# Mixed attention, convolution and gated feed-forward network over 256 tokens

A Trainium2 kernel in Tile, and a series of changes to it. Each change is traced through the code, then its result is given.

The kernel keeps 256 tokens of width 1024 in two SBUF tiles `x[tb]` and runs feed-forward, attention, pooling and convolution stages that each add their result to `x` in `tail`. Weights stream through `wrp` by DMA, are split into high and low F32R parts in `whp`, and feed matmuls; the sums of all matmuls lie in the PSUM pools `psb` and `psz`. Python generators driven by `co`, `at`, `poll` and `need` decide the order in which PE instructions are written, and PE follows that order through `manual_schedule`. Scratch tiles rotate through the 18 slots of `slp`, and Tile generates the semaphores for every dependency between engines and DMAs.

## The inputs

The reference program's inputs, by name, type and shape:

~~~text
x: float32 [1, 256, 1024]
positions: int32 [1, 256]
ffn1_norm: float32 [1, 1024]
ffn1_w_gate: float32 [1, 1024, 2816]
ffn1_w_up: float32 [1, 1024, 2816]
ffn1_w_down: float32 [1, 2816, 1024]
mix_norm: float32 [1, 1024]
w_in: float32 [1, 1024, 5120]
b_gate: float32 [1, 2048]
w_branch_moba: float32 [1, 512, 1024]
w_branch_sb: float32 [1, 512, 1024]
w_out: float32 [1, 1024, 1024]
ffn2_norm: float32 [1, 1024]
ffn2_w_gate: float32 [1, 1024, 2816]
ffn2_w_up: float32 [1, 1024, 2816]
ffn2_w_down: float32 [1, 2816, 1024]
final_norm: float32 [1024]
mem_2: float32 [1, 256, 1024]
g_mix_2: float32 [2, 1024]
g_xa_2: float32 [2, 1024]
g_mem_2: float32 [2, 1024]
xa_wq_2: float32 [2, 1024, 512]
xa_wkv_2: float32 [2, 1024, 1024]
xa_wo_2: float32 [2, 512, 1024]
xa_gq_2: float32 [2, 128]
xa_gk_2: float32 [2, 128]
g_ffn_2: float32 [2, 1024]
w_gate_2: float32 [2, 1024, 2816]
w_up_2: float32 [2, 1024, 2816]
w_down_2: float32 [2, 2816, 1024]
e_w_in_2: float32 [1, 1024, 2568]
e_b_f_2: float32 [1, 8]
e_g_v_2: float32 [1, 512]
e_w_s_2: float32 [1, 4, 128, 128]
e_b_s_2: float32 [1, 4, 128]
e_g_qn_2: float32 [1, 64]
e_g_kn_2: float32 [1, 64]
e_w_out_2: float32 [1, 1024, 1024]
o_w_in_2: float32 [1, 1024, 2048]
o_w_pool_2: float32 [1, 4, 128, 128]
o_s_pool_2: float32 [1, 512]
o_conv_w_2: float32 [1, 3, 512]
o_w_out_2: float32 [1, 1024, 1024]
~~~

## The kernel

This version passes the check below. Parts that the changes do not touch are left out, as marked.

~~~python
import heapq
import math
from contextlib import ExitStack
import numpy as np
import concourse.bass as bass
import concourse.tile as tile
from concourse import mybir
from concourse._compat import with_exitstack
F32 = mybir.dt.float32
F32R = mybir.dt.float32r
I32 = mybir.dt.int32
AF = mybir.ActivationFunctionType
ALU = mybir.AluOpType
AX = mybir.AxisListType
NEG = -(2.0 ** 100)
EPS = 1e-6
NR, NH, NS, NX = 3, 5, 18, 6
OFF, NSPL, OFFM = 100, 4, 50
NWARM, D_HOLD = 16, 4500.0
P_SB, P_MO, P_FX = 5000.0, 5200.0, 2800.0
D_NORM, D_MEM, D_SB1, D_SB2, D_ROPE, D_SM1, D_SM2, D_FIN = 3400.0, 8000.0, 3600.0, 2200.0, 3500.0, 3200.0, 1600.0, 2000.0
D_GV, P_GV = 6500.0, 1500.0
D_CU1, D_N2, D_N1, D_V, D_FF, D_GM2, D_SC, D_GM, P_MEM = 2000.0, 4200.0, 3000.0, 1800.0, 3500.0, 4000.0, 1.0, 8000.0, 1000.0
D_KC, D_QC, D_AUG, D_U1, D_U2, D_CUM = 5000.0, 5500.0, 6000.0, 5000.0, 1400.0, 3000.0
SW = 528
VEC_ROWS = {}
# ... lines 27 to 31 left out
NVEC = _r
C_ID, C_MN, C_MT, C_GE, C_LE, C_ONE, C_FR, NCST = 0, 128, 384, 640, 768, 896, 1024, 1032
C_B0, C_B1, C_BX, NBAND = 0, 512, 1024, 1088
TRACE = None
CUR = ['']
def _constants():
    i = np.arange(128)
    c = np.zeros((128, NCST), np.float32)
    c[:, C_ID:C_ID + 128] = np.eye(128)
    for r in range(2):
        c[:, C_MN + r * 128:C_MN + (r + 1) * 128] = np.where(i[None, :] > i[:, None], NEG, 0.0)
        c[:, C_MT + r * 128:C_MT + (r + 1) * 128] = np.where(i[:, None] >= i[None, :], NEG, 0.0)
    c[:, C_GE:C_GE + 128] = i[:, None] >= i[None, :]
    c[:, C_LE:C_LE + 128] = i[:, None] <= i[None, :]
    c[:, C_ONE:C_ONE + 128] = 1.0
    c[:, C_FR:C_FR + 8] = (np.float32(500000.0) ** (-np.arange(8, dtype=np.float32) * np.float32(2.0) / np.float32(16)))[None]
    return c
def _bands():
    i = np.arange(128)
    c = np.zeros((128, NBAND), np.float32)
    s, t = i[:, None], i[None, :]
    for g, w in enumerate((2, 4, 8, 16)):
        inside = (s <= t) & (s > t - w)
        cnt = np.minimum(t + 1, w)
        c[:, C_B0 + g * 128:C_B0 + (g + 1) * 128] = inside / cnt - (s == t)
        c[:, C_B1 + g * 128:C_B1 + (g + 1) * 128] = inside / float(w) - (s == t)
        tt = np.arange(16)[None, :] + 128
        c[:, C_BX + g * 16:C_BX + (g + 1) * 16] = (s > tt - w) / float(w)
    return c
@with_exitstack
def tile_net(ctx: ExitStack, tc: tile.TileContext, I: dict, out: bass.AP):
    nc = tc.nc
    act, dve, pool, pe = nc.scalar, nc.vector, nc.gpsimd, nc.tensor
    cst = ctx.enter_context(tc.tile_pool(name="cst", bufs=1))
    wrp = ctx.enter_context(tc.tile_pool(name="wr", bufs=NR))
    whp = ctx.enter_context(tc.tile_pool(name="wh", bufs=NH))
    xp = ctx.enter_context(tc.tile_pool(name="xp", bufs=NX))
    slp = ctx.enter_context(tc.tile_pool(name="sl", bufs=NS))
    smp = ctx.enter_context(tc.tile_pool(name="sm", bufs=24))
    psb = ctx.enter_context(tc.tile_pool(name="psb", bufs=5, space=bass.MemoryType.PSUM))
    psz = ctx.enter_context(tc.tile_pool(name="psz", bufs=3, space=bass.MemoryType.PSUM))
    def S(name="s"):
        return slp.tile([128, SW], F32, tag="s", name=name)
    def SR(name="r"):
        t = slp.tile([128, SW], F32, tag="s", name=name)
        return t.bitcast(F32R)[:, 0:512].rearrange("p (a t) -> p a t", a=2)
    def X4(name="x4"):
        return xp.tile([128, 4, 2, 256], F32R, tag="x", name=name)
    def sm(name="m"):
        return smp.tile([128, 16], F32, tag="m", name=name)
    def PS(name="b"):
        return psb.tile([128, 512], F32, tag="b", name=name)
    def PZ(name="z"):
        return psz.tile([128, 512], F32, tag="z", name=name)
    clock, seq, events = [0.0], [0], []
    def at(delay, fn):
        seq[0] += 1
        heapq.heappush(events, (clock[0] + delay, seq[0], fn))
    def fire():
        due, _, fn = heapq.heappop(events)
        clock[0] = max(clock[0], due)
        fn()
    def poll():
        while events and events[0][0] <= clock[0]:
            fire()
    def co(gen, delay=0.0):
        tok = [False]
        def step():
            try:
                d = next(gen)
            except StopIteration:
                tok[0] = True
                return
            at(d, step)
# ... lines 106 to 110 left out
    def need(*toks):
        for t in toks:
            while not t[0]:
                fire()
    def mm(o, l, r, start=True, stop=True):
        n = 1
        for d in r.shape[1:]:
            n *= d
        clock[0] += n / 2.4 * (1 if n >= 256 and r.dtype == F32R else 4)
        i = pe.matmul(o, l, r, start=start, stop=stop)
        if TRACE is not None:
            import sys as _s
            f = _s._getframe(1)
            TRACE[i.ins.name] = (f.f_code.co_name, f.f_lineno, CUR[0])
    def tbs(tb):
        return slice(tb * 128, tb * 128 + 128)
    ctx.enter_context(tc.manual_schedule(engines={mybir.EngineType.PE}))
    def XF(name="xf"):
        return xp.tile([128, 2048], F32, tag="x", name=name)
    plan = []
    def plan_cols(key, w, cols, kb=8):
        n = 2048 // kb
        for c in cols:
            plan.append((key, w[:, c * n:(c + 1) * n].rearrange("(k p) c -> p k c", p=128), kb))
    def plan_rows(key, w, order=None):
        for r in order or range(w.shape[0] // 256):
            plan.append((key, w[r * 256:(r + 1) * 256, :].rearrange("(k p) c -> p k c", p=128), 2))
    def plan_ffn(key, wg, wu, wd):
        for p in range(11):
            plan_cols(key + "g", wg, [p])
            plan_cols(key + "u", wu, [p])
        plan_rows(key + "d", wd)
    EORDER = [2, 3, 0, 1]
# ... lines 144 to 154 left out
    for l in range(2):
        if l == 0:
# ... lines 157 to 162 left out
            plan_rows("ewout", I["e_w_out_2"][0], EORDER)
        else:
            w = I["o_w_in_2"][0]
            plan_cols("zc", w, [0, 1])
# ... lines 167 to 175 left out
        plan_ffn(f"s{l}", I["w_gate_2"][l], I["w_up_2"][l], I["w_down_2"][l])
    st = {"load": 0, "split": 0, "get": 0, "done": 0}
    raw, split = {}, {}
    def load_next():
        i = st["load"]
        if i >= len(plan):
            return
        st["load"] += 1
        key, ap, kb = plan[i]
        t = wrp.tile([128, 2048], F32, tag="w", name=f"w_{key}{i}")
        d = t.rearrange("p (k c) -> p k c", k=kb)
        if i:
            nc.sync.dma_start(d, ap)
        else:
            nc.sync.dma_start(d[:, 0:4, :], ap[:, 0:4, :])
            nc.sync.dma_start(x[1], xin[1])
            nc.sync.dma_start(d[:, 4:8, :], ap[:, 4:8, :])
        raw[i] = t
    def split_next():
        i = st["split"]
        if i >= len(plan):
            return
        st["split"] += 1
        key, ap, kb = plan[i]
        t = raw.pop(i)
        hl = whp.tile([128, 2, 2048], F32R, tag="h", name=f"h_{key}{i}")
# ... lines 202 to 204 left out
        for c in range(NSPL):
            s = slice(c * (2048 // NSPL), (c + 1) * (2048 // NSPL))
            act.activation(hi[:, s], t[:, s], AF.Copy)
            dve.tensor_sub(lo[:, s], t[:, s], hi[:, s].bitcast(F32))
        tc.cur_priority = p0
        split[i] = (hi.rearrange("p (k c) -> p k c", k=kb), lo.rearrange("p (k c) -> p k c", k=kb))
    def get(key):
        i = st["get"]
        assert plan[i][0] == key, (plan[i][0], key)
        while st["split"] <= i:
            fire()
        st["get"] += 1
        CUR[0] = f"{key}{i}"
        return split.pop(i)
    def done(n=1):
        for _ in range(n):
            st["done"] += 1
            while st["split"] < min(st["done"] + NH, st["load"]):
                split_next()
                load_next()
    def mm_ws(o, W, jj, aT, m=128):
        hi, lo = W
        nk = hi.shape[1]
        cs = slice(jj * m, jj * m + m)
        for k in range(nk):
            xh, xl = aT(k)[:, 0, :], aT(k)[:, 1, :]
            mm(o, hi[:, k, cs], xh, k == 0, False)
            mm(o, hi[:, k, cs], xl, False, False)
            mm(o, lo[:, k, cs], xh, False, k == nk - 1)
            poll()
    def mm_nat(o, W, aT, tb):
        hi, lo = W
        nk = hi.shape[1]
        for k in range(nk):
            xh, xl = aT(k)[:, 0, tbs(tb)], aT(k)[:, 1, tbs(tb)]
            mm(o, xh, hi[:, k, :], k == 0, False)
            mm(o, xh, lo[:, k, :], False, False)
            mm(o, xl, hi[:, k, :], False, k == nk - 1)
            poll()
    def mm_rows(acc, W, kk, a, tb, n, first, last):
        hi, lo = W
        ah, al = a[:, 0, tbs(tb)], a[:, 1, tbs(tb)]
        ns = slice(n * 512, (n + 1) * 512)
        mm(acc, ah, hi[:, kk, ns], first, False)
        mm(acc, ah, lo[:, kk, ns], False, False)
        mm(acc, al, hi[:, kk, ns], False, last)
        poll()
    def nat_skew(key, aT, toks):
        W = [get(key), get(key)]
        bk = [PS("pn"), PS("pn")]
        for tb in range(2):
            need(toks[tb])
            for i in range(2):
                mm_nat(bk[tb][:, i * 256:(i + 1) * 256], W[i], aT, tb)
            if tb == 1:
                done(2)
            yield bk[tb]
    def nat_piece(key, aT):
        W = get(key)
        bk = PS("pn")
        for tb in range(2):
            mm_nat(bk[:, tb * 256:(tb + 1) * 256], W, aT, tb)
        done()
        return bk
    def ws_piece(key, aT):
        W = get(key)
        bk = PS("pw")
        for jj in range(2):
            mm_ws(bk[:, jj * 256:jj * 256 + 256], W, jj, aT)
        done()
        return bk
    def tail(W, aT, accs, started, coef, post, atoks=None):
        n = len(W)
        toks = []
        order = [(h, i) for i in range(n) for h in range(2)] if atoks else [(h, i) for h in range(2) for i in range(n)]
        for tb in range(2):
            for h, i in order:
                if atoks:
                    need(atoks[tb][i])
                for kk in range(2):
                    mm_rows(accs[tb][h], W[i], kk, aT(2 * i + kk), tb, h, not started and i == 0 and kk == 0,
                            i == n - 1 and kk == 1)
                if i == n - 1:
                    s = slice(h * 512, (h + 1) * 512)
                    with tc.high_priority():
                        if coef == 1.0:
                            dve.tensor_add(x[tb][:, s], accs[tb][h], x[tb][:, s])
                        else:
                            dve.scalar_tensor_tensor(x[tb][:, s], accs[tb][h], coef, x[tb][:, s], ALU.mult, ALU.add)
            toks.append(co(post(tb)))
        nxt["tok"] = toks
        if "stt" in nxt:
            a, b = nxt["sqr"], nxt["stt"]
            def held():
                with tc.issue_after(a.ins), tc.issue_after(b.ins):
                    done(n)
            at(D_HOLD, held)
        else:
            done(n)
    def out_proj(key, n, aT, post, atoks=None, mid=()):
        accs = [[PS("acc"), PS("acc")] for _ in range(2)]
        W = [get(key), get(key)]
        if n == 4:
            for tb in range(2):
                for i in range(2):
                    for kk in range(2):
                        for h in range(2):
                            mm_rows(accs[tb][h], W[i], kk, aT(2 * i + kk), tb, h, i == 0 and kk == 0, False)
                    if tb == 1:
                        done()
            need(*mid)
            W = [get(key), get(key)]
            tail(W, lambda k: aT(4 + k), accs, True, 1.0, post)
        else:
            tail(W, aT, accs, False, 1.0, post, atoks)
    x = [cst.tile([128, 1024], F32, name=f"x{tb}") for tb in range(2)]
    xin = I["x"].rearrange("o (b p) d -> (o b) p d", p=128)
    act.preload_act_table_set("silu_and_others")
    ck = cst.tile([128, NCST], F32, name="ck")
    for i in range(2):
        nc.sync.dma_start(x[0][:, i * 512:(i + 1) * 512], xin[0][:, i * 512:(i + 1) * 512])
    nc.sync.dma_start(ck[:, 0:128], I["cst"][:, 0:128])
    def bcast(dst, src, n):
        nc.sync.dma_start(dst, src.rearrange("(o n) -> o n", o=1).broadcast_to([128, n]))
    def gains(src):
        g = [S("g")[:, 0:512], S("g")[:, 0:512]]
        for i in range(2):
            bcast(g[i], src[i * 512:(i + 1) * 512], 512)
        return g
    g1 = gains(I["ffn1_norm"][0])
    for _ in range(NR):
        load_next()
    vec = cst.tile([128, NVEC], F32, name="vec")
    pos_i = cst.tile([128, 2], I32, name="pos_i")
    def late_loads():
        nc.sync.dma_start(ck[:, 128:NCST], I["cst"][:, 128:NCST])
        nc.sync.dma_start(vec, I["vec"])
        nc.gpsimd.dma_start(pos_i, I["positions"].rearrange("o (b p) -> (o p) b", p=128))
    ident = ck[:, C_ID:C_ID + 128]
    cr = cst.tile([128, 640], F32R, name="cr")
    mhalf = cst.tile([128, 16], F32, name="mhalf")
    dve.memset(mhalf, -0.5)
    def col(name, i=0):
        r, c = VEC_ROWS[name]
        return vec[:, r + i:r + i + 1]
    def transposes(t, srcs, rows=128):
        clock[0] += 107.0 * len(srcs)
        for i, a in enumerate(srcs):
            pe.transpose(t[0:rows, i * 128:(i + 1) * 128], a, ident)
    def row_rstd(halves, junk):
        ss, v, r = sm("ss"), sm("v"), sm("rs")
        for i in range(2):
            nxt["sqr"] = act.activation(junk[i], halves[i], AF.Square, accum_out=ss[:, i:i + 1])
        dve.tensor_scalar(v[:, 0:1], ss[:, 0:1], 1.0 / 1024, EPS, ALU.mult, ALU.add)
        dve.scalar_tensor_tensor(v[:, 1:2], ss[:, 1:2], 1.0 / 1024, v[:, 0:1], ALU.mult, ALU.add)
        pool.tensor_tensor(r[:, 0:1], v[:, 1:2], mhalf[:, 0:1], ALU.pow)
        return r[:, 0:1]
    warm = cst.tile([128, 128], F32, name="warm")
    dve.memset(warm, 0.0)
    wps = PZ("warm")
    for _ in range(NWARM):
        pe.matmul(wps[:, 0:128], warm, warm, start=True, stop=True)
    def halves_of(t):
        return [t[:, 0:512], t[:, 512:1024]]
    def split_to(hi, lo, src, scale=None):
        if scale is None:
            act.activation(hi, src, AF.Copy)
            dve.tensor_sub(lo, src, hi.bitcast(F32))
        else:
            act.activation(hi, src, AF.Copy, scale=scale)
            dve.scalar_tensor_tensor(lo, src, scale, hi.bitcast(F32), ALU.mult, ALU.subtract)
    def blocks(t, a=4):
        return t.rearrange("p (k t) -> p k t", k=a)
    def norm_T(src, g, dst, tb, r=None, lat=None):
        xs = [S("xs")[:, 0:512], S("xs")[:, 0:512]]
        with tc.high_priority():
            if r is None:
                r = row_rstd(src, xs)
            for i in range(2):
                nxt["stt"] = dve.scalar_tensor_tensor(xs[i], src[i], r, g[i], ALU.mult, ALU.mult)
        yield lat or D_NORM
        for i in range(2):
            with tc.high_priority():
                t = PZ("t")
                transposes(t, [xs[i][:, tbs(k)] for k in range(4)])
                split_to(dst[i][:, :, 0, tbs(tb)], dst[i][:, :, 1, tbs(tb)], blocks(t))
            yield 100
    def kview(tiles):
        return lambda k: tiles[k // 4][:, k % 4]
    nxt = {}
    def norm_post(src):
        g = gains(src)
        def post(tb):
            if tb == 0:
                nxt["xT"] = [X4("xT"), X4("xT")]
            return norm_T(halves_of(x[tb]), g, nxt["xT"], tb)
        return post
    def ffn(key, coef, mk_post):
        aT = kview(nxt["xT"])
        hx = [X4("hT"), X4("hT")]
        hs = {}
        def hT(j):
            return hx[j // 4][:, j % 4] if j < 8 else hs[j]
        W = [get(key + "g"), get(key + "u")]
        toks, ftok = nxt["tok"], []
        def first(bk, tb):
            a = S("a")
            act.activation(a[:, 0:256], bk[:, 0:256], AF.Silu)
            dve.tensor_tensor(a[:, 256:512], a[:, 0:256], bk[:, 256:512], ALU.mult)
            yield D_FF
            t = PZ("t")
            transposes(t, [a[:, 256:384], a[:, 384:512]])
            split_to(hx[0][:, 0:2, 0, tbs(tb)], hx[0][:, 0:2, 1, tbs(tb)], blocks(t[:, 0:256], 2))
        bks = [PS("gu"), PS("gu")]
        for a, tb in ((0, 0), (0, 1), (1, 0), (1, 1)) if key == "f1" else ((0, 0), (1, 0), (0, 1), (1, 1)):
            need(toks[tb])
            mm_nat(bks[tb][:, a * 256:(a + 1) * 256], W[a], aT, tb)
            if a == 1:
                ftok.append(co(first(bks[tb], tb)))
        done(2)
        for p in range(1, 11):
            W = [get(key + "g"), get(key + "u")]
            for jj in range(2):
                j = 2 * p + jj
                bk = PS("gu")
                for i in range(2):
                    mm_ws(bk[:, i * 256:(i + 1) * 256], W[i], jj, aT)
                a = S("a")
                act.activation(a[:, 0:256], bk[:, 0:256], AF.Silu)
                dve.tensor_tensor(a[:, 256:512], a[:, 0:256], bk[:, 256:512], ALU.mult)
                if j >= 8:
                    hs[j] = SR("hT")
                split_to(hT(j)[:, 0, :], hT(j)[:, 1, :], a[:, 256:512])
            done(2)
        need(*ftok)
        acc = [[PS("acc"), PS("acc")] for _ in range(2)]
        for p in range(8):
            W = get(key + "d")
            for kk in range(2):
                for tb in range(2):
                    for n in range(2):
                        mm_rows(acc[tb][n], W, kk, hT(2 * p + kk), tb, n, p == 0 and kk == 0, False)
            done()
            if p == 4:
                post = mk_post()
        W = [get(key + "d") for _ in range(3)]
        tail(W, lambda k: hT(16 + k), acc, True, coef, post)
    nxt["xT"] = [X4("xT"), X4("xT")]
    nxt["tok"] = [co(norm_T(halves_of(x[0]), g1, nxt["xT"], 0, None, 1.0))]
    h0 = nxt["sqr"], nxt["stt"]
    nxt["tok"].append(co(norm_T(halves_of(x[1]), g1, nxt["xT"], 1, None, D_N1)))
    with tc.issue_after(h0[0].ins), tc.issue_after(h0[1].ins):
        split_next()
    load_next()
    with tc.issue_after(nxt["sqr"].ins), tc.issue_after(nxt["stt"].ins):
        split_next()
    load_next()
    for _ in range(NH - 2):
        split_next()
        load_next()
    at(10000.0, late_loads)
    ffn("f1", 0.5, lambda: norm_post(I["mix_norm"][0]))
    dve.tensor_copy(cr, ck[:, 0:640])
    identR, mnR, mtR = cr[:, 0:128], cr[:, C_MN:C_MN + 256], cr[:, C_MT:C_MT + 256]
    cc = cst.tile([128, 2, 4, 16], F32, name="cc")
    sn = cst.tile([128, 2, 4, 16], F32, name="sn")
    hb = cst.tile([128, 16], F32, name="hb")
    def tables():
        pf = sm("pf")
        dve.tensor_copy(pf[:, 0:2], pos_i)
        c1 = 6.28125
        rest = 2 * math.pi - c1
        c2 = float((np.array([rest], np.float32).view(np.uint32) & np.uint32(0xFFFFF000)).view(np.float32)[0])
        c3 = float(np.float32(rest - c2))
        pi_f = float(np.nextafter(np.float32(math.pi), np.float32(0)))
        for tb in range(2):
            an, kf, r, s2 = sm("an")[:, 0:8], sm("kf")[:, 0:8], sm("r")[:, 0:8], sm("s2")
            dve.tensor_scalar(an, ck[:, C_FR:C_FR + 8], pf[:, tb:tb + 1], None, ALU.mult)
            dve.tensor_scalar(kf, an, 1.0 / (2 * math.pi), None, ALU.mult)
            dve.tensor_scalar(kf, kf, 12582912.0, None, ALU.add)
            dve.tensor_scalar(kf, kf, -12582912.0, None, ALU.add)
            dve.scalar_tensor_tensor(r, kf, -c1, an, ALU.mult, ALU.add)
            dve.scalar_tensor_tensor(r, kf, -c2, r, ALU.mult, ALU.add)
            dve.scalar_tensor_tensor(r, kf, -c3, r, ALU.mult, ALU.add)
# ... lines 489 to 492 left out
            for h in range(4):
                for o in (0, 8):
                    dve.tensor_scalar(cc[:, tb, h, o:o + 8], s2[:, 0:8], -2.0, 1.0, ALU.mult, ALU.add)
                    dve.tensor_scalar(sn[:, tb, h, o:o + 8], s2[:, 8:16], 1.0 if o else -1.0, None, ALU.mult)
        r0 = VEC_ROWS["b_gate"][0]
        dve.tensor_scalar(hb, vec[:, r0:r0 + 16], 0.5, None, ALU.mult)
    tables()
    aT = kview(nxt["xT"])
    def to_yT(src, yT, tb):
        t = PZ("t")
        transposes(t, [src[:, tbs(k)] for k in range(4)])
        split_to(yT[:, :, 0, tbs(tb)], yT[:, :, 1, tbs(tb)], blocks(t))
    def after(toks, gen):
        while not all(t[0] for t in toks):
            yield 300.0
        yield from gen
    def pair(t, pr):
        return t[pr // 2][:, (pr % 2) * 256:(pr % 2) * 256 + 256]
    vb = [S("vb"), S("vb")]
    for tb, bk in enumerate(nat_skew("sbv", aT, nxt["tok"])):
        act.activation(vb[tb][:, 0:512], bk, AF.Copy)
    qb, kb_ = [S("qb"), S("qb")], [S("kb"), S("kb")]
    for dst, sc in ((qb, 0.125), (kb_, 1.0)):
        for p in range(2):
            bk = ws_piece("sbqk", aT)
            last = act.activation(dst[p][:, 0:512], bk, AF.Copy, scale=sc)
    def sb_head(h, ob):
        pr, r = h // 2, (h % 2) * 64
        q, k = pair(qb, pr)[r:r + 64], pair(kb_, pr)[r:r + 64]
        z = PZ("z")
        mm(z[:, 0:256], identR, mtR, True, False)
        mm(z[:, 0:128], k[:, 0:128], q[:, 0:128], False, False)
        mm(z[:, 128:256], k[:, 128:256], q[:, 128:256], False, True)
        mm(z[:, 256:384], k[:, 0:128], q[:, 128:256])
        zs, a = S("zs")[:, 0:384], S("a")[:, 0:384]
        act.activation(a, z[:, 0:384], AF.Abs)
        dve.tensor_copy(zs, z[:, 0:384])
        act.activation(a, a, AF.Exp, scale=-1.0)
        act.activation(a, a, AF.Ln, bias=1.0)
        dve.scalar_tensor_tensor(a, zs, 0.0, a, ALU.max, ALU.add)
        yield D_SB1
        c = PZ("c")
        ge, one = ck[:, C_GE:C_GE + 128], ck[:, C_ONE:C_ONE + 128]
        mm(c[:, 0:256], ge, a[:, 0:256])
        mm(c[:, 256:384], ge, a[:, 256:384], True, False)
        mm(c[:, 256:384], one, a[:, 128:256], False, True)
        dve.tensor_sub(zs, zs, c[:, 0:384])
        act.activation(zs, zs, AF.Exp)
        yield D_SB2
        hs = slice(h * 64, h * 64 + 64)
        mm(ob[0][:, hs], zs[:, 0:128], vb[0][:, hs])
        mm(ob[1][:, hs], zs[:, 256:384], vb[0][:, hs], True, False)
        mm(ob[1][:, hs], zs[:, 128:256], vb[1][:, hs], False, True)
    ybT = X4("ybT")
    def sb_finish(ob):
        ys = [S("yn")[:, 0:512] for _ in range(2)]
        for tb in range(2):
            act.activation(ys[tb], ob[tb], AF.Copy)
        yield 1500.0
        for tb in range(2):
            to_yT(ys[tb], ybT, tb)
    with tc.issue_after(last.ins):
        act.preload_act_table_set("natural_log_exp_and_others")
    ob = [PS("ob"), PS("ob")]
    sbt = [co(sb_head(h, ob), 1200.0 + P_SB * h) for h in range(8)]
    sbt.append(co(after(list(sbt), sb_finish(ob))))
    def rope_T(bk, dst):
        qr = S("qr")[:, 0:512]
        act.activation(qr, bk, AF.Copy)
        b3, q3 = bk.rearrange("p (h d) -> p h d", d=64), qr.rearrange("p (h d) -> p h d", d=64)
        t1 = S("rt")
        ta = t1[:, 0:128].rearrange("p (h d) -> p h d", d=16)
        tb_ = t1[:, 128:256].rearrange("p (h d) -> p h d", d=16)
        c_, s_ = cc.rearrange("p b h d -> p (b h) d"), sn.rearrange("p b h d -> p (b h) d")
        dve.tensor_tensor(ta, b3[:, :, 0:16], c_, ALU.mult)
        dve.tensor_tensor(tb_[:, :, 0:8], b3[:, :, 8:16], s_[:, :, 0:8], ALU.mult)
        dve.tensor_tensor(tb_[:, :, 8:16], b3[:, :, 0:8], s_[:, :, 8:16], ALU.mult)
        dve.tensor_add(q3[:, :, 0:16], ta, tb_)
        yield D_ROPE
        t = PZ("t")
        transposes(t, [qr[:, tb * 256 + pr * 128:tb * 256 + pr * 128 + 128] for pr in range(2) for tb in range(2)])
        act.activation(dst[:, 0:512], t, AF.Copy)
    qa, ka = [S("qa"), S("qa")], [S("ka"), S("ka")]
    rtok = []
# ... lines 577 to 580 left out
    for p in range(2):
        act.activation(va[p].rearrange("p b c -> p (b c)"), nat_piece("moba", aT), AF.Copy)
    def softmax_head(h, q, k, v, scale, sums, ob):
        z = PZ("z")
        mm(z[:, 0:256], identR, mnR, True, False)
        mm(z[:, 0:128], q[:, 0:128], k[:, 0:128], False, False)
        mm(z[:, 128:256], q[:, 128:256], k[:, 128:256], False, True)
        mm(z[:, 256:384], q[:, 128:256], k[:, 0:128])
        m = sm("mx")
# ... lines 590 to 600 left out
        pt = S("pt")
        act.activation(pt[:, 0:384], t[:, 0:384], AF.Copy)
        yield D_SM2
        hs = slice(h * 64, h * 64 + 64)
        mm(ob[0][:, hs], pt[:, 0:128], v(h, 0))
        mm(ob[1][:, hs], pt[:, 256:384], v(h, 0), True, False)
        mm(ob[1][:, hs], pt[:, 128:256], v(h, 1), False, True)
    def softmax_finish(sums, yT, ob):
        rc = sm("rc")
        dve.reciprocal(rc, sums)
        ys = [S("yn")[:, 0:512] for _ in range(2)]
        for tb in range(2):
            dve.tensor_tensor(ys[tb].rearrange("p (h d) -> p h d", d=64),
                              ob[tb].rearrange("p (h d) -> p h d", d=64),
                              rc[:, tb * 8:tb * 8 + 8].rearrange("p (h o) -> p h o", o=1).to_broadcast([128, 8, 64]),
                              ALU.mult)
        yield D_FIN
        for tb in range(2):
            to_yT(ys[tb], yT, tb)
    yaT = X4("yaT")
    sums = sm("sums")
    ob = [PS("ob"), PS("ob")]
    def moba(h):
        r = (h % 2) * 64
        return softmax_head(h, pair(qa, h // 2)[r:r + 64], pair(ka, h // 2)[r:r + 64],
                            lambda h, tb: va[h // 4][:, tb, (h % 4) * 64:(h % 4) * 64 + 64], 0.125, sums, ob)
    need(*sbt[:8])
    need(*rtok)
    mt = [co(moba(h), 1.0 + P_MO * h) for h in range(8)]
    mt.append(co(after(list(mt), softmax_finish(sums, yaT, ob))))
    gx = [XF("gt"), XF("gt")]
    gt = [gx[p // 4][:, (p % 4) * 512:(p % 4) * 512 + 512] for p in range(8)]
# ... lines 633 to 640 left out
    for c in range(2):
        W = [get("bra"), get("brb")]
        for jj in range(4):
            j = c * 4 + jj
            bk = PS("br")
            mm_ws(bk[:, 0:256], W[0], jj, lambda k: yaT[:, k])
            mm_ws(bk[:, 256:512], W[1], jj, lambda k: ybT[:, k])
            a = S("ma")
            o = (j % 2) * 256
            dve.scalar_tensor_tensor(a[:, 0:256], gt[j // 2][:, o:o + 256], 1.0, bk[:, 0:256], ALU.add, ALU.mult)
            dve.scalar_tensor_tensor(a[:, 256:512], gt[4 + j // 2][:, o:o + 256], 1.0, bk[:, 256:512], ALU.add, ALU.mult)
            dve.tensor_add(a[:, 0:256], a[:, 0:256], a[:, 256:512])
            split_to(mT[c][:, jj, 0, :], mT[c][:, jj, 1, :], a[:, 0:256], 0.5)
        done(2)
    out_proj("wout", 4, kview(mT), norm_post(I["ffn2_norm"][0]))
    def mk_post_first():
        fg = gains(I["final_norm"])
        gm = gains(I["g_mix_2"][0])
        def post(tb):
# ... lines 660 to 665 left out
            with tc.high_priority():
# ... lines 667 to 674 left out
                dve.scalar_tensor_tensor(v[:, 1:2], ss[:, 3:4], 1.0 / 1024, v[:, 4:5], ALU.mult, ALU.add)
                pool.tensor_tensor(r[:, 0:2], v[:, 0:2], mhalf[:, 0:2], ALU.pow)
            gen = norm_T(xg, gm, nxt["xT"], tb, r[:, 1:2], D_N2)
            yield next(gen)
# ... lines 679 to 693 left out
        def scale(mb):
            p0 = tc.cur_priority
            tc.cur_priority = p0 + OFFM
            j = S("j")[:, 0:512]
            r = row_rstd(msl[mb], [j, j])
            for i in range(2):
                dve.scalar_tensor_tensor(msl[mb][i], msl[mb][i], r, g[i], ALU.mult, ALU.mult)
            tc.cur_priority = p0
        def turn(mb, dst):
            for i in range(2):
                t = PZ("t")
                transposes(t, [msl[mb][i][:, tbs(k)] for k in range(4)])
                split_to(dst[i][:, :, 0, tbs(mb)], dst[i][:, :, 1, tbs(mb)], blocks(t))
                yield P_MEM
        def go():
            dst = [X4("mT"), X4("mT")]
            nxt["mtok"] = [co(turn(mb, dst), 1.0 + 2 * P_MEM * mb) for mb in range(2)]
            nxt["mT"] = kview(dst)
        return scale, go
    def head_norm(src, dst, nh, hd):
        sq = S("sq")[:, 0:512]
        nxt["sq"] = act.activation(sq, src, AF.Square)
        ss, v, r = sm("ss")[:, 0:nh], sm("v")[:, 0:nh], sm("rs")[:, 0:nh]
        dve.reduce_sum(ss, sq.rearrange("p (h d) -> p h d", d=hd), axis=AX.X)
        dve.tensor_scalar(v, ss, 1.0 / hd, EPS, ALU.mult, ALU.add)
        pool.tensor_tensor(r, v, mhalf[:, 0:nh], ALU.pow)
        dve.tensor_tensor(dst, src.rearrange("p (h d) -> p h d", d=hd),
                          r.rearrange("p (h o) -> p h o", o=1).to_broadcast([128, nh, hd]), ALU.mult)
# ... lines 722 to 728 left out
        def k_chain(p, bk):
            n = S("xn")[:, 0:512]
            head_norm(bk, n.rearrange("p (h d) -> p h d", d=128), 4, 128)
            yield D_KC
            t = PZ("t")
            transposes(t, [n[:, (mb * 2 + i) * 128:(mb * 2 + i + 1) * 128] for i in range(2) for mb in range(2)])
            act.activation(kT[p][:, 0:512], t, AF.Copy, scale=gk)
            yield 900.0
        def q_chain(tb, bk):
            n = S("xn")[:, 0:512]
            head_norm(bk, n.rearrange("p (h d) -> p h d", d=128), 4, 128)
            yield D_QC
            t = PZ("t")
            transposes(t, [n[:, tbs(k)] for k in range(4)])
            for i in range(2):
                d3 = blocks(qT[i][:, 0:512], 2)[:, :, tbs(tb)]
                act.activation(d3, blocks(t[:, i * 256:(i + 1) * 256], 2), AF.Copy, scale=gq)
            yield 1000.0
# ... lines 747 to 797 left out
    def even():
# ... lines 799 to 869 left out
        atok = []
        for key, isq, g, dst in (("fq", True, gq[:, 0:1], qT), ("fk", False, gk, kT)):
            for p in range(2):
                atok.append(co(aug(p, nat_piece(key, aT), isq, g, dst)))
        sums = sm("sums")
        ybT, yaT = X4("ybT"), X4("yaT")
        ob = [PS("ob"), PS("ob")]
        def fox(h):
            return softmax_head(h, qT[h // 2][0:66, (h % 2) * 256:(h % 2) * 256 + 256],
                                kT[h // 2][0:66, (h % 2) * 256:(h % 2) * 256 + 256],
                                lambda h, tb: fv[tb][:, h * 64:h * 64 + 64], 1.0, sums, ob)
        turn = [0]
        def head(h):
            while not (atok[h // 4][0] and atok[2 + h // 4][0] and turn[0] == h):
                yield 200.0
            def nxt_turn():
                turn[0] = h + 1
            at(P_FX, nxt_turn)
            yield from fox(h)
        pool.memset(ws[64:128, :, 0:64], 0.0)
        scale_mem, go_mem = mem_T(0)
        ft = [co(head(h), 1.0 + h) for h in range(8)]
        ft.append(co(after(list(ft), softmax_finish(sums, ybT, ob))))
        gv, ut = [S("gv")[:, 0:512] for _ in range(2)], [S("ut")[:, 0:512] for _ in range(2)]
        for p in range(2):
            act.activation(gv[p], nat_piece("gv", aT), AF.Copy)
            at(D_SC, lambda p=p: scale_mem(p))
        for p in range(2):
            act.activation(ut[p], ws_piece("gu", aT), AF.Copy)
        need(*ft[:8])
        with tc.issue_after(nxt["exp"].ins):
            for t in gv + ut:
                act.activation(t, t, AF.Gelu_apprx_tanh)
        def gmlp(p):
# ... lines 904 to 911 left out
            for i in range(2):
                g = p * 2 + i
                s = slice(i * 256, i * 256 + 256)
                dve.scalar_tensor_tensor(blocks(t[:, s], 2), blocks(b[:, s], 2), col("e_g_v_2", g),
                                         bsb[:, tbs(g)].rearrange("p (o t) -> p o t", o=1).to_broadcast([128, 2, 128]),
                                         ALU.mult, ALU.add)
            dve.tensor_tensor(t, t, ut[p], ALU.mult)
            split_to(yaT[:, 2 * p:2 * p + 2, 0, :], yaT[:, 2 * p:2 * p + 2, 1, :], blocks(t, 2))
            yield 2500.0
        gtok = [co(gmlp(p)) for p in range(2)]
        need(*ft)
        at(D_GM, go_mem)
        y = kview([ybT, yaT])
        post = norm_post(I["g_xa_2"][0])
        out_proj("ewout", 4, y, post, None, gtok)
    def odd():
        aT = kview(nxt["xT"])
        wp = S("wp")[:, 0:512].rearrange("p (g d) -> p g d", g=4)
        nc.sync.dma_start(wp, I["o_w_pool_2"][0].rearrange("g c d -> c g d"))
        bd = [S("bd")[:, 0:512], S("bd")[:, 0:512], S("bd")[:, 0:64]]
        for t, o, n in zip(bd, (C_B0, C_B1, C_BX), (512, 512, 64)):
            nc.sync.dma_start(t, I["bands"][:, o:o + n])
        zc = [S("zc")[:, 0:512] for _ in range(2)]
        for tb, bk in enumerate(nat_skew("zc", aT, nxt["tok"])):
            act.activation(zc[tb], bk, AF.Copy)
        ycT, ydT = X4("ycT"), X4("ydT")
        def pools(gp):
            yield 1500.0 + 2500.0 * gp
            b = PZ("pl")
            for i in range(2):
# ... lines 942 to 944 left out
                mm(b[:, o:o + 128], zc[0][:, tbs(g)], b0)
                mm(b[:, o + 128:o + 144], zc[1][:, tbs(g)], b1[:, 0:16], True, False)
                mm(b[:, o + 128:o + 144], zc[0][:, tbs(g)], bx, False, True)
                mm(b[:, o + 144:o + 256], zc[1][:, tbs(g)], b1[:, 16:128])
            pt = S("plT")[:, 0:512]
            act.activation(pt, b, AF.Copy)
            yield 1500.0
            b2 = PZ("pl2")
            for i in range(2):
                mm(b2[:, i * 256:i * 256 + 256], wp[:, gp * 2 + i, :], pt[:, i * 256:i * 256 + 256])
            for i in range(2):
                g = gp * 2 + i
                split_to(ycT[:, g, 0, :], ycT[:, g, 1, :], b2[:, i * 256:i * 256 + 256], col("o_s_pool_2", g))
        ptok = [co(pools(gp)) for gp in range(2)]
        hd = [S("hd")[:, 0:512] for _ in range(2)]
        for p in range(2):
            act.activation(hd[p], ws_piece("hd", aT), AF.Copy)
        xg = [S("xg").rearrange("p (a t) -> p a t", a=2) for _ in range(2)]
        cv = [S("cv")[:, 0:512] for _ in range(2)]
        for p in range(2):
            pool.memset(xg[p][:, :, 0:2], 0.0)
            b = ws_piece("gc", aT)
            dve.tensor_tensor(xg[p][:, :, 2:258], blocks(b, 2), blocks(hd[p], 2), ALU.mult)
            for jj in range(2):
                j = 2 * p + jj
                c = cv[p][:, jj * 256:jj * 256 + 256]
                dve.tensor_scalar(c, xg[p][:, jj, 0:256], col("o_conv_w_2", j), None, ALU.mult)
                dve.scalar_tensor_tensor(c, xg[p][:, jj, 1:257], col("o_conv_w_2", 4 + j), c, ALU.mult, ALU.add)
                dve.scalar_tensor_tensor(c, xg[p][:, jj, 2:258], col("o_conv_w_2", 8 + j), c, ALU.mult, ALU.add)
        scale_mem, go_mem = mem_T(1)
        for mb in range(2):
            scale_mem(mb)
        for p in range(2):
            W = get("gb")
            for jj in range(2):
                b = PS("pg")
                mm_ws(b[:, 0:256], W, jj, aT)
                t = S("yd")[:, 0:256]
                dve.tensor_tensor(t, b[:, 0:256], cv[p][:, jj * 256:jj * 256 + 256], ALU.mult)
                split_to(ydT[:, 2 * p + jj, 0, :], ydT[:, 2 * p + jj, 1, :], t)
            done()
        need(*ptok)
        at(D_GM2, go_mem)
        out_proj("owout", 4, kview([ycT, ydT]), norm_post(I["g_xa_2"][1]))
    def last_post(tb):
        nc.sync.dma_start(out.rearrange("o (b p) d -> (o b) p d", p=128)[tb], x[tb])
        yield 1.0
    even()
    xattn(0, lambda: norm_post(I["g_ffn_2"][0]))
    ffn("s0", 1.0, lambda: norm_post(I["g_mix_2"][1]))
    odd()
    xattn(1, lambda: norm_post(I["g_ffn_2"][1]))
    ffn("s1", 1.0, lambda: last_post)
    assert st["get"] == len(plan)
_DIRECT = ["x", "positions", "ffn1_norm", "mix_norm", "ffn2_norm", "g_mix_2", "g_xa_2", "g_mem_2", "g_ffn_2", "ffn1_w_gate", "ffn1_w_up", "ffn1_w_down", "w_in", "w_branch_moba", "w_branch_sb", "w_out",
           "ffn2_w_gate", "ffn2_w_up", "ffn2_w_down", "final_norm", "mem_2", "xa_wq_2", "xa_wkv_2", "xa_wo_2",
           "w_gate_2", "w_up_2", "w_down_2", "e_w_in_2", "e_b_f_2", "e_b_s_2", "e_w_out_2", "o_w_in_2",
           "o_w_pool_2", "o_w_out_2"]
def _arrays(inputs):
    a = {n: np.ascontiguousarray(inputs[n]) for n in _DIRECT}
    rows = []
    for n, (r, c) in VEC_ROWS.items():
        v = np.asarray(inputs[n]).reshape(-1)
        if n in ("e_g_qn_2", "e_g_kn_2"):
            v = np.concatenate([v, np.ones(64, np.float32)])
        rows.append(v.reshape(c, 128))
    a["vec"] = np.ascontiguousarray(np.concatenate(rows).T)
    a["wsT"] = np.ascontiguousarray(np.asarray(inputs["e_w_s_2"])[0].transpose(0, 2, 1))
    a["cst"] = _constants()
    a["bands"] = _bands()
    return a
def kernel(**inputs):
    import concourse.bacc as bacc
    from concourse.bass_utils import run_bass_kernel_spmd
    nc = bacc.Bacc("TRN2", target_bir_lowering=False, num_devices=1)
    arrays = {f"in_{n}_dram": a for n, a in _arrays(inputs).items()}
    I = {n[3:-5]: nc.dram_tensor(n, a.shape, mybir.dt.from_np(a.dtype), kind="ExternalInput").ap()
         for n, a in arrays.items()}
    out = nc.dram_tensor("out_0_dram", (1, 256, 1024), F32, kind="ExternalOutput").ap()
    with tile.TileContext(nc) as tc:
        tile_net(tc, I, out)
    r = run_bass_kernel_spmd(nc, [arrays], core_ids=[0])
    return r.results[0]["out_0_dram"]
~~~

## The check

Each version is built for the chip and then run in the instruction-level simulator with its race detector on. The run must end, and the outputs must be finite and agree with the reference within bounds. A version can fail by a data race (a PSUM bank conflict among them), a semaphore race, a deadlock, NaN or inf, wrong values, a read of memory that it has not written, or a refusal by the build. The simulator fills memory that was never written with NaN and refuses most reads of bytes that still belong to an earlier tile. Tile gives a tile its slot at its first write; tiles of one tag take their slots in the order in which the code first writes them, while other ready work may be reordered; a deadlock over slots is found when the kernel is built.

## Change 1, to the kernel above

~~~diff
--- before.py
+++ after.py
@@ -275,6 +275,7 @@
         return bk
     def tail(W, aT, accs, started, coef, post, atoks=None):
         n = len(W)
+        o = out.rearrange("o (b p) d -> (o b) p d", p=128) if st["get"] == len(plan) else None
         toks = []
         order = [(h, i) for i in range(n) for h in range(2)] if atoks else [(h, i) for h in range(2) for i in range(n)]
         for tb in range(2):
@@ -284,7 +285,13 @@
                 for kk in range(2):
                     mm_rows(accs[tb][h], W[i], kk, aT(2 * i + kk), tb, h, not started and i == 0 and kk == 0,
                             i == n - 1 and kk == 1)
-                if i == n - 1:
+                if i == n - 1 and o is not None:
+                    m = 2 if tb and h else 1
+                    for c in range(m):
+                        s = slice(h * 512 + c * (512 // m), h * 512 + (c + 1) * (512 // m))
+                        dve.tensor_add(x[tb][:, s], accs[tb][h][:, s.start - h * 512:s.stop - h * 512], x[tb][:, s])
+                        (nc.scalar if c else nc.sync).dma_start(o[tb][:, s], x[tb][:, s])
+                elif i == n - 1:
                     s = slice(h * 512, (h + 1) * 512)
                     with tc.high_priority():
                         if coef == 1.0:
@@ -341,7 +348,7 @@
         nc.sync.dma_start(vec, I["vec"])
         nc.gpsimd.dma_start(pos_i, I["positions"].rearrange("o (b p) -> (o p) b", p=128))
     ident = ck[:, C_ID:C_ID + 128]
-    cr = cst.tile([128, 640], F32R, name="cr")
+    cr = cst.tile([128, 896], F32R, name="cr")
     mhalf = cst.tile([128, 16], F32, name="mhalf")
     dve.memset(mhalf, -0.5)
     def col(name, i=0):
@@ -359,7 +366,7 @@
         dve.scalar_tensor_tensor(v[:, 1:2], ss[:, 1:2], 1.0 / 1024, v[:, 0:1], ALU.mult, ALU.add)
         pool.tensor_tensor(r[:, 0:1], v[:, 1:2], mhalf[:, 0:1], ALU.pow)
         return r[:, 0:1]
-    warm = cst.tile([128, 128], F32, name="warm")
+    warm = S("warm")[:, 0:128]
     dve.memset(warm, 0.0)
     wps = PZ("warm")
     for _ in range(NWARM):
@@ -464,7 +471,9 @@
         load_next()
     at(10000.0, late_loads)
     ffn("f1", 0.5, lambda: norm_post(I["mix_norm"][0]))
-    dve.tensor_copy(cr, ck[:, 0:640])
+    dve.tensor_copy(cr[:, 0:768], ck[:, 0:768])
+    dve.tensor_copy(cr[:, 768:896], ck[:, C_ONE:C_ONE + 128])
+    geR, oneR = cr[:, C_GE:C_GE + 128], cr[:, 768:896]
     identR, mnR, mtR = cr[:, 0:128], cr[:, C_MN:C_MN + 256], cr[:, C_MT:C_MT + 256]
     cc = cst.tile([128, 2, 4, 16], F32, name="cc")
     sn = cst.tile([128, 2, 4, 16], F32, name="sn")
@@ -520,37 +529,38 @@
         pr, r = h // 2, (h % 2) * 64
         q, k = pair(qb, pr)[r:r + 64], pair(kb_, pr)[r:r + 64]
         z = PZ("z")
-        mm(z[:, 0:256], identR, mtR, True, False)
+        mm(z[:, 0:512].rearrange("p (a t) -> p a t", t=256)[:, :, 0:128], identR, blocks(mtR, 2), True, False)
         mm(z[:, 0:128], k[:, 0:128], q[:, 0:128], False, False)
-        mm(z[:, 128:256], k[:, 128:256], q[:, 128:256], False, True)
-        mm(z[:, 256:384], k[:, 0:128], q[:, 128:256])
+        mm(z[:, 256:384], k[:, 128:256], q[:, 128:256], False, True)
+        mm(z[:, 128:256], k[:, 0:128], q[:, 128:256])
         zs, a = S("zs")[:, 0:384], S("a")[:, 0:384]
+        ah, al = S("ah").bitcast(F32R)[:, 0:512], S("al").bitcast(F32R)[:, 0:512]
+        for t in (ah, al):
+            pool.memset(t[:, 384:512].bitcast(F32), 0.0)
         act.activation(a, z[:, 0:384], AF.Abs)
         dve.tensor_copy(zs, z[:, 0:384])
         act.activation(a, a, AF.Exp, scale=-1.0)
         act.activation(a, a, AF.Ln, bias=1.0)
         dve.scalar_tensor_tensor(a, zs, 0.0, a, ALU.max, ALU.add)
+        split_to(ah[:, 0:384], al[:, 0:384], a)
         yield D_SB1
         c = PZ("c")
-        ge, one = ck[:, C_GE:C_GE + 128], ck[:, C_ONE:C_ONE + 128]
-        mm(c[:, 0:256], ge, a[:, 0:256])
-        mm(c[:, 256:384], ge, a[:, 256:384], True, False)
-        mm(c[:, 256:384], one, a[:, 128:256], False, True)
+        mm(c[:, 0:384], geR, ah[:, 0:384], True, False)
+        mm(c[:, 0:384], geR, al[:, 0:384], False, False)
+        mm(c[:, 128:384], oneR, ah[:, 256:512], False, False)
+        mm(c[:, 128:384], oneR, al[:, 256:512], False, True)
         dve.tensor_sub(zs, zs, c[:, 0:384])
         act.activation(zs, zs, AF.Exp)
         yield D_SB2
         hs = slice(h * 64, h * 64 + 64)
-        mm(ob[0][:, hs], zs[:, 0:128], vb[0][:, hs])
-        mm(ob[1][:, hs], zs[:, 256:384], vb[0][:, hs], True, False)
-        mm(ob[1][:, hs], zs[:, 128:256], vb[1][:, hs], False, True)
+        o = pair(ob, pr)[r:r + 64]
+        mm(o, vb[0][:, hs], zs[:, 0:256], True, False)
+        mm(o[:, 128:256], vb[1][:, hs], zs[:, 256:384], False, True)
     ybT = X4("ybT")
     def sb_finish(ob):
-        ys = [S("yn")[:, 0:512] for _ in range(2)]
-        for tb in range(2):
-            act.activation(ys[tb], ob[tb], AF.Copy)
-        yield 1500.0
-        for tb in range(2):
-            to_yT(ys[tb], ybT, tb)
+        for i in range(2):
+            split_to(ybT[:, 2 * i:2 * i + 2, 0, :], ybT[:, 2 * i:2 * i + 2, 1, :], blocks(ob[i], 2))
+        yield 1.0
     with tc.issue_after(last.ins):
         act.preload_act_table_set("natural_log_exp_and_others")
     ob = [PS("ob"), PS("ob")]
@@ -987,7 +997,6 @@
         at(D_GM2, go_mem)
         out_proj("owout", 4, kview([ycT, ydT]), norm_post(I["g_xa_2"][1]))
     def last_post(tb):
-        nc.sync.dma_start(out.rearrange("o (b p) d -> (o b) p d", p=128)[tb], x[tb])
         yield 1.0
     even()
     xattn(0, lambda: norm_post(I["g_ffn_2"][0]))
~~~

The change stores `out` from the last `tail` by column pieces instead of from `last_post`, takes `warm` from `slp`, and reworks `sb_head` with reordered score blocks, split F32R sums and a transposed `ob`. Two things are to be checked: whether every matmul in `sb_head` reads and accumulates the blocks that the new column order of `z` puts there, and whether the pieces stored in `tail` cover `out` with final sums.

The mask matmul starts `z` and writes columns 0:128 and 256:384. Keys 0 with queries 0 and keys 1 with queries 1 add there with start False; keys 0 with queries 1 then fill 128:256 with start True. The Trainium skill's page "PSUM — Partial Sum Buffer" says such a start clears written bits, not data. `geR` sums 0:384 of `ah` and `al`, and `oneR` adds their columns 256:512, the keys-1 block and 128 zeroed columns, into `c[:, 128:384]`, so `oneR` adds a keys-1 sum to the cross block alone. `vb[0]` takes `zs[:, 0:256]`, and `vb[1]` adds `zs[:, 256:384]` for queries 1. Every block is read where it lies.

`ffn` makes its last three `get` calls before `tail`, so `o` is set in the final `tail` alone. Each add follows the stop matmul at `i == n - 1`. The pieces are 0:512 and 512:1024 for `tb` 0, then 0:512, 512:768 and 768:1024 for `tb` 1. Each store reads what its add wrote, a dependency that Tile guards, so all 256 rows receive final sums.

Verdict: it passes the check.

Result: the version passed the check.

## Change 2, to the kernel above

~~~diff
--- before.py
+++ after.py
@@ -359,7 +359,7 @@
         dve.scalar_tensor_tensor(v[:, 1:2], ss[:, 1:2], 1.0 / 1024, v[:, 0:1], ALU.mult, ALU.add)
         pool.tensor_tensor(r[:, 0:1], v[:, 1:2], mhalf[:, 0:1], ALU.pow)
         return r[:, 0:1]
-    warm = cst.tile([128, 128], F32, name="warm")
+    warm = S("warm")[:, 0:128]
     dve.memset(warm, 0.0)
     wps = PZ("warm")
     for _ in range(NWARM):
~~~

The change takes `warm` as the first 128 columns of an `slp` tile with tag "s" instead of as a tile of its own in `cst`. Two things are to be checked: whether the slot that `warm` takes among the `NS` slots is released so that later "s" tiles can be written, and whether `dve.memset` covers every byte of `warm` that the warm-up matmuls read.

`gains(I["ffn1_norm"][0])` writes two "s" tiles first, so `warm` is the third of 18. Its accessors are one `dve.memset` and the 16 matmuls of the `NWARM` loop. These matmuls are written ahead of every transpose and stage matmul, so PE reaches them first, and they need only the memset and `wps`, the first tile in a pool of three "z" slots. None of them waits on a later "s" tile. Tile releases a slot once all accessors have finished, so this one comes free without help from later work and can close no circle of waiting tiles. A later tile in the slot is ordered behind that release.

The name `warm` is the slice of columns 0:128 over 128 partitions, which is 512 bytes per partition. `dve.memset(warm, 0.0)` receives exactly this slice, and `pe.matmul(wps[:, 0:128], warm, warm, start=True, stop=True)` uses the same slice for both operands. The other 400 columns of the 528 are neither written nor read, so no matmul meets unwritten bytes.

Verdict: it passes the check.

Result: the version passed the check.

## Change 3, to the kernel above

~~~diff
--- before.py
+++ after.py
@@ -520,11 +520,14 @@
         pr, r = h // 2, (h % 2) * 64
         q, k = pair(qb, pr)[r:r + 64], pair(kb_, pr)[r:r + 64]
         z = PZ("z")
-        mm(z[:, 0:256], identR, mtR, True, False)
+        mm(z[:, 0:512].rearrange("p (a t) -> p a t", t=256)[:, :, 0:128], identR, blocks(mtR, 2), True, False)
         mm(z[:, 0:128], k[:, 0:128], q[:, 0:128], False, False)
-        mm(z[:, 128:256], k[:, 128:256], q[:, 128:256], False, True)
-        mm(z[:, 256:384], k[:, 0:128], q[:, 128:256])
+        mm(z[:, 256:384], k[:, 128:256], q[:, 128:256], False, True)
+        mm(z[:, 128:256], k[:, 0:128], q[:, 128:256])
         zs, a = S("zs")[:, 0:384], S("a")[:, 0:384]
+        ah, al = S("ah").bitcast(F32R)[:, 0:512], S("al").bitcast(F32R)[:, 0:512]
+        for t in (ah, al):
+            pool.memset(t[:, 384:512].bitcast(F32), 0.0)
         act.activation(a, z[:, 0:384], AF.Abs)
         dve.tensor_copy(zs, z[:, 0:384])
         act.activation(a, a, AF.Exp, scale=-1.0)
~~~

The change moves the score blocks of `z` in `sb_head` to a new column order, with the mask written to two separate blocks, and adds tiles `ah` and `al` whose last 128 columns are zeroed. Two things are to be checked: whether the matmuls into `c` and `ob` take each block from the columns where `z` now holds it, and whether the slots of `ah` and `al` are released.

After the diff, `z` holds keys 0 with queries 0 in columns 0:128, keys 0 with queries 1 in 128:256, and keys 1 with queries 1 in 256:384. The elementwise lines keep that order in `a` and `zs`. The later matmuls still assume the last two blocks the other way round. `c[:, 256:384]` takes `ge` times `a[:, 256:384]` plus `one` times `a[:, 128:256]`, so the keys-1 block gains the keys-0 sum, while the keys-0 block in 128:256 lacks the keys-1 sum.

In `ob[1]`, `zs[:, 256:384]` multiplies `vb[0]` and `zs[:, 128:256]` multiplies `vb[1]`. The masked weights of keys 1 thus fall on the values of keys 0, and the unmasked weights of keys 0 fall on the values of keys 1, future tokens included. Every head gives wrong rows for tokens 128 to 255, and they flow through `ybT` into `x`.

`ah` and `al` are touched only by `pool.memset`, so their slots are released after it. The kernel ends with finite but wrong values.

Verdict: it gives wrong values.

Result: the version gave wrong values.

~~~text
output 0 (1, 256, 1024): relative error 9.111e-01 (under 2e-2 is asked for); farthest at (0, 214, 93): -31.679054260253906 for 16.089187622070312
~~~

## Change 4, on top of change 1

~~~diff
--- before.py
+++ after.py
@@ -997,6 +997,7 @@
         at(D_GM2, go_mem)
         out_proj("owout", 4, kview([ycT, ydT]), norm_post(I["g_xa_2"][1]))
     def last_post(tb):
+        nc.sync.dma_start(out.rearrange("o (b p) d -> (o b) p d", p=128)[tb], x[tb])
         yield 1.0
     even()
     xattn(0, lambda: norm_post(I["g_ffn_2"][0]))
~~~

The change puts the whole-block store of `x[tb]` to `out` back into `last_post`, beside the column-piece stores that the last `tail` issues. Two things are to be checked: whether the two sets of writes to the same bytes of `out` are ordered so that no race arises, and whether `x[tb]` holds its final sums in all columns when the whole-block store reads it.

The last `tail` stores `x[tb][:, s]` in five pieces, four through `nc.sync` and one through `nc.scalar`; `last_post` then stores all 1024 columns of the same block through `nc.sync`. The Trainium skill's page "DMA: Bandwidth & Descriptors" says that a shared queue does not order two DMAs, so queue order settles nothing here. Tile does: it records the write-after-write pair on the overlapping bytes of `out` and generates the semaphore wait between the earlier piece and the whole block. Both sets also carry equal values, since they copy the same elements of `x[tb]`.

For each `tb`, the loop over `order` adds columns 0:512 at `h` 0 and 512:1024 at `h` 1, each after its stop matmul. Only then does `co(post(tb))` create the generator, so the whole-block read is written after every add to that block and waits on them as read-after-write. The adds for `tb` 1 write `x[1]` and leave `x[0]` alone. The second store therefore rewrites `out` with the same final sums.

Verdict: it passes the check.

Result: the version passed the check.
